# A change to a kernel

A Trainium2 kernel in raw Bass. Each change is traced through the code before it is run; then its result is given, and at the end why.

## The inputs

From the reference program:

~~~python
D_MODEL = 1024
BATCH = 1
SEQ = 128
DEPTH = 2
DEC_BATCH = 1
DEC_SEQ = 128
PAST_LEN = 128
GRID_W = 64
N_EVEN = (DEPTH + 1) // 2
N_ODD = DEPTH // 2
MLA_HEADS = 8
QK_NOPE = 64
QK_ROPE = 32
QK_HEAD = QK_NOPE + QK_ROPE
V_HEAD = 64
Q_LORA = 256
KV_LORA = 128
ROPE_THETA = 10000.0
MLA_WIDTH = MLA_HEADS * V_HEAD
SC_GROUPS = 8
SC_WIDTH = D_MODEL // 2
SC_KERNEL = 3
IN0_WIDTH = Q_LORA + KV_LORA + QK_ROPE + 3 * SC_WIDTH
IN0_SPLITS = (Q_LORA, Q_LORA + KV_LORA, Q_LORA + KV_LORA + QK_ROPE,
              Q_LORA + KV_LORA + QK_ROPE + SC_WIDTH, Q_LORA + KV_LORA + QK_ROPE + 2 * SC_WIDTH)
CONF_KERNEL = 31
D_FF = 2816
N_EXPERTS = 8
TOP_K = 2
D_FF_EXPERT = 3584
Q_BLOCK = 128
EPS = 1e-6
kernel_name = "hybrid_mla_shortconv_conformer_moe_dit_step"
~~~

The reference program's inputs, by name, type and shape:

~~~text
x_prompt: float32 [1, 128, 1024]
x_sample: float32 [1, 128, 1024]
cache_ckv: float32 [1, 1, 128, 128]
cache_kpe: float32 [1, 1, 128, 32]
c: float32 [1, 1024]
c_ctx: float32 [1024]
ada_w: float32 [2, 1024, 6144]
ada_b: float32 [2, 6144]
norm_mix: float32 [2, 1024]
norm_ffn: float32 [2, 1024]
w_in: float32 [1, 1024, 1952]
q_a_norm: float32 [1, 256]
w_qb: float32 [1, 256, 768]
kv_a_norm: float32 [1, 128]
w_kvb: float32 [1, 128, 1024]
q_norm: float32 [1, 96]
k_norm: float32 [1, 96]
w_sc: float32 [1, 3, 512]
w_o: float32 [1, 1024, 1024]
ffn_gu: float32 [1, 1024, 5632]
ffn_down: float32 [1, 2816, 1024]
conv_pw1: float32 [1, 1024, 2048]
conv_pw1_b: float32 [1, 2048]
conv_dw: float32 [1, 31, 1024]
conv_dw_b: float32 [1, 1024]
conv_ln_g: float32 [1, 1024]
conv_ln_b: float32 [1, 1024]
conv_pw2: float32 [1, 1024, 1024]
conv_pw2_b: float32 [1, 1024]
router: float32 [1, 1024, 8]
moe_gu: float32 [1, 8, 1024, 7168]
moe_down: float32 [1, 8, 3584, 1024]
~~~

## The kernel

This version passes the check below. Parts that the changes do not touch are left out, as marked.

~~~python
import concourse.bass as bass
from concourse import mybir
from contextlib import ExitStack
F32 = mybir.dt.float32
F32R = mybir.dt.float32r
I32 = mybir.dt.int32
ALU = mybir.AluOpType
ACT = mybir.ActivationFunctionType
AX = mybir.AxisListType.X
P = 128
D = 1024
KT = D // P
KH = KT // 2
TILES = 2
TOK = TILES * P
HEADS, NOPE, ROPE, VH = 8, 64, 32, 64
QK = NOPE + ROPE
Q_LORA, KV_LORA = 256, 128
SC = 512
# ... lines 20 to 22 left out
D_FF, D_FFE, EXPERTS = 2816, 3584, 8
UNIT = 256
UC = UNIT // P
EPS = 1e-6
SCALE = float(QK) ** -0.5
# ... lines 28 to 34 left out
C_ID, C_BEFORE, C_ONES, C_IOTA = 0, P, 2 * P, 3 * P
# ... lines 36 to 99 left out
STREAM = {p: n for n, p in enumerate(ORDER)}
DIRECT = [p for p in ORDER if p[0] == "ada"]
SPLIT = [p for p in ORDER if p[0] != "ada"]
NUM = {p: n for n, p in enumerate(SPLIT)}
DNUM = {p: n for n, p in enumerate(DIRECT)}
N_DENSE = len(ORDER)
N_SPLIT = len(SPLIT)
UNITS_E = D_FFE // UNIT
STREAM_E = ffn_stream(UNITS_E)
NUM_E = {p: n for n, p in enumerate(STREAM_E)}
# ... lines 110 to 115 stand in the diff
def build(nc, t, outs):
    ctx = ExitStack()
    with ctx:
        def sb(name, shape, dt=F32, where=None):
            return (where or ctx).enter_context(nc.sbuf_tensor(name, shape, dt))
        ring = ExitStack()
        raw = sb("raw", [P, RAWS, PIECE], where=ring)
        ring.close()
# ... lines 124 to 129 left out
        ph = ExitStack()
        upH = sb("upH", [P, 2, UC, TOK], F32R, where=ph)
        upL = sb("upL", [P, 2, UC, TOK], F32R, where=ph)
        ph.close()
        ph = ExitStack()
        vTpad = sb("vTpad", [P, SCC, TILES, P + 2], where=ph)
        ph.close()
        sb("up_space", [P, 4 * UC * TOK])
        ph = ExitStack()
        gate = sb("gate", [P, TILES, D], where=ph)
        xrow = sb("xrow", [P, TILES, D], where=ph)
        tokH = sb("tokH", [P, TILES, D], F32R, where=ph)
        tokL = sb("tokL", [P, TILES, D], F32R, where=ph)
        outH = sb("outH", [P, D], F32R, where=ph)
        outL = sb("outL", [P, D], F32R, where=ph)
        eact = sb("eact", [P, 2, UNIT], where=ph)
        pick = sb("pick", [P, TILES, 2 * P], where=ph)
        pickR = sb("pickR", [P, TILES, 2 * P], F32R, where=ph)
        backR = sb("backR", [P, TILES, P], F32R, where=ph)
        route = sb("route", [P, EXPERTS, 4], where=ph)
        rt = sb("rt", [P, 16, TILES, EXPERTS], where=ph)
        ecol = sb("ecol", [P, 4], where=ph)
        gcol = sb("gcol", [P, 4], where=ph)
        flag = sb("flag", [1, 1], I32, where=ph)
        ph.close()
        ph = ExitStack()
        qT = sb("qT", [QK, TILES, HEADS, P], where=ph)
        kT = sb("kT", [QK, 3, HEADS, P], where=ph)
        work = sb("work", [P, 4 * HEADS * QK], where=ph)
        vals = sb("vals", [P, 3, HEADS, VH], where=ph)
        gbT = sb("gbT", [P, SCC, TOK], where=ph)
        zq = sb("zq", [P, 2, TOK], where=ph)
        zc = sb("zc", [P, 3, P], where=ph)
        zp = sb("zp", [P, TOK], where=ph)
        kpe = sb("kpe", [P, 3, ROPE], where=ph)
        kpe_t = sb("kpe_t", [P, 3, ROPE], where=ph)
        rope_t = sb("rope_t", [P, HEADS, ROPE], where=ph)
        rope_tab = sb("rope_tab", [P, 4, ROPE], where=ph)
        ph.close()
        ph = ExitStack()
        act = sb("act", [P, 2, UC, TOK], where=ph)
        ph.close()
        ph = ExitStack()
        sb("row_space", [P, 2 * TILES * D], where=ph)
        uT = sb("uT", [P, KT, TILES, P + 2 * PAD], where=ph)
        sg = sb("sg", [P, UC, TILES, P], where=ph)
# ... lines 176 to 181 stand in the diff
        cond = sb("cond", [P, KT, 32])
        mod = sb("mod", [P, 2, 6, KT, 2])
        aff = sb("aff", [P, KT, 2])
        gate_b = sb("gate_b", [P, 512])
        lgT = sb("lgT", [EXPERTS, TOK])
# ... lines 187 to 193 stand in the diff
        hid4 = hid[:, :, :].rearrange("p k (t n) -> p k t n", t=TILES)
        xhat = hid[:, :, :].rearrange("p k n -> p (k n)").rearrange("p (t d) -> p t d", t=TILES)
        heads_raw = work[:, 0:2 * HEADS * QK].rearrange("p (s h d) -> p s h d", s=2, h=HEADS)
        heads_sq = work[:, 2 * HEADS * QK:4 * HEADS * QK].rearrange("p (s h d) -> p s h d", s=2, h=HEADS)
        prob_c = work[:, 0:HEADS * P].rearrange("p (h n) -> p h n", h=HEADS)
        prob_l = work[:, HEADS * P:3 * HEADS * P].rearrange("p (h n) -> p h n", h=HEADS)
# ... lines 200 to 208 left out
        def S(name):
            if name not in sems:
                sems[name] = ctx.enter_context(nc.semaphore(name))
            return sems[name]
# ... lines 213 to 219 left out
            def do(self, ins, name):
                self.eng.wait_ge(S(name), self.mark(ins, name))
# ... lines 222 to 245 left out
            return v[:, :, u * UNIT:(u + 1) * UNIT], v[:, :, ff + u * UNIT:ff + (u + 1) * UNIT]
        def col_part(w, kh, c0, cw):
            return w.rearrange("(h k p) n -> h p k n", p=P, k=KH)[kh][:, :, c0:c0 + cw]
        def product(eng, *piece):
            eng.wait_ge(S("piece_used"), NUM[piece] + 1)
        def wide_bank(m):
# ... lines 252 to 257 stand in the diff
            def load(n, piece):
                slot = n % RAWS
                arrived = S(f"raw_in{slot}")
                if n >= RAWS:
                    last = ORDER[n - RAWS]
                    if last in DNUM:
# ... lines 264 to 267 left out
                if kind in ("ffn", "pw1") and piece[1] != "d":
                    w, ff = (t["ffn_gu"][0], D_FF) if kind == "ffn" else (t["conv_pw1"][0], D)
                    dst = w_slot(raw, slot, (KH, 2, UNIT))
                    g, u = gu_parts(w, ff, piece[2], "ab".index(piece[1]))
                    sp.dma_start(dst[:, :, 0, :], g).then_inc(arrived, 16)
                    sp.dma_start(dst[:, :, 1, :], u).then_inc(arrived, 16)
                    return
                if kind == "ffn":
                    dst = w_slot(raw, slot, (UC, D))
                    src = t["ffn_down"][0].rearrange("(u c p) n -> u p c n", p=P, c=UC)[piece[2]]
                elif kind == "ada":
                    (l, q), k = divmod(piece[1], 3), piece[2]
                    dst = raw[:, slot, :]
                    src = t["ada_w"][l][k * P:(k + 1) * P, q * GROUP:(q + 1) * GROUP]
                elif kind == "win":
                    dst = w_slot(raw, slot, (KH, SC))
                    src = col_part(t["w_in"][0], piece[2], W_CHUNK[piece[1]], SC)
                elif kind == "qb":
                    dst = w_slot(raw, slot, (2, HEADS * QK))
                    src = t["w_qb"][0].rearrange("(k p) n -> p k n", p=P)
                elif kind == "kvb":
                    dst = w_slot(raw, slot, (1, D))
                    src = t["w_kvb"][0].rearrange("(k p) n -> p k n", p=P)
                else:
                    w = t["w_o"][0] if kind == "wo" else t["conv_pw2"][0]
                    dst = w_slot(raw, slot, (KH, 512))
                    src = col_part(w, piece[2], piece[1] * 512, 512)
                sp.dma_start(dst, src).then_inc(arrived, 16)
            for n, piece in enumerate(ORDER):
                load(n, piece)
            def expert_load(e, first, i, free):
                slot = (first + i) % RAWS
                free()
                sp.dma_start(raw[:, slot, :], t["moe"][bass.ds(e, 1), i]).then_inc(S(f"raw_in{slot}"), 16)
            def experts(passes):
                first, split = N_DENSE + passes * EXPERTS * PER_E, N_SPLIT + passes * EXPERTS * PER_E
# ... lines 304 to 309 left out
                lead = RAWS if passes == 0 else 0
                for i in range(lead):
                    expert_load(0, first, i, lambda: dense_free(i))
                for i in range(lead, PER_E if lead else 0):
                    expert_load(0, first, i, lambda: sp.wait_ge(S("piece_used"), split + i - RAWS + 1))
                def loads(e):
                    for i in range(PER_E):
                        expert_load(e, first, i,
                                    lambda: sp.wait_ge(S("piece_used"), e * PER_E + (split + i - RAWS + 1)))
                if passes:
# ... lines 320 to 325 left out
            def write_out(passes):
                for i, (h, tt) in enumerate([(h, tt) for h in range(2) for tt in range(TILES)]):
                    cols = slice(h * 512, (h + 1) * 512)
                    sp.wait_ge(S("y_ready"), 4 * passes + i + 1)
                    sp.dma_start(outs[tt][0][:, cols], xrow[:, tt, cols]).then_inc(S("y_out"), 16)
                sp.wait_ge(S("y_out"), 64 * (passes + 1))
# ... lines 332 to 343 left out
        def expert_value(first, i):
            slot = (first + i) % RAWS
            within = 16 * sum(1 for m in range(i + 1) if (first + m) % RAWS == slot)
            per = 16 * (PER_E // RAWS)
            passes = (first - N_DENSE) // (EXPERTS * PER_E)
            return slot_total(slot) + passes * EXPERTS * per + within, per
        @block.gpsimd
        def _(pool):
            st = Steps(pool)
            st.do(pool.memset(small[:, 0:8], -0.5), "exponent")
            def inverse_root(c0, cw):
                pool.wait_ge(S("ms_ready"), st.n.get("rstd_ready", 0) + 1)
                st.mark(pool.tensor_tensor(small[:, c0:c0 + cw], small[:, c0:c0 + cw], small[:, 0:cw], ALU.pow),
# ... lines 357 to 366 left out
            for half, p0 in enumerate((64, 96)):
                src = t["ada_b"][1:2, 5 * D + half * 512:5 * D + (half + 1) * 512]
# ... lines 369 to 377 left out
            st.mark(pool.tensor_tensor(
                xT[:, :, :].rearrange("p k (t n) -> p (k t) n", t=TILES),
                xT[:, :, :].rearrange("p k (t n) -> p (k t) n", t=TILES),
                cat(pw2_gb[:, :, :]).unsqueeze(2).to_broadcast([P, KT * TILES, P]), ALU.add), "x_biased")
            inverse_root(NORM_C, 2)
            pool.wait_ge(S("gate_row"), 2)
            for half, p0 in enumerate((64, 96)):
                pool.dma_start(gate_d[:, half * 512:(half + 1) * 512], gate_b[p0:p0 + TILES, :]).then_inc(S("gate_kept"), 16)
            pool.wait_ge(S("gate_kept"), 32)
            for tt in range(TILES):
                pool.dma_start(gate[:, tt, :], gate_d[tt:tt + 1, :].partition_broadcast(P)).then_inc(S("gate_in"), 16)
# ... lines 389 to 394 stand in the diff
            st = Steps(a)
            a.dma_start(par[:, :], t["params"]).then_inc(S("par_in"), 16)
            a.dma_start(const[:, :], t["table"]).then_inc(S("const_in"), 16)
            for h in range(2):
                a.dma_start(xT[:, h * KH:(h + 1) * KH, :], t["x"][:, h * KH:(h + 1) * KH, :]).then_inc(S(f"x_in{h}"), 16)
            a.dma_start(zc[:, 2, :], t["cache_ckv"]).then_inc(S("cache_in"), 16)
            a.dma_start(kpe[:, 2, :], t["cache_kpe"]).then_inc(S("cache_in"), 16)
            def high_part(n, w=PIECE):
# ... lines 403 to 406 left out
                a.activation(high[:, n % SPLITS, 0:w], raw[:, m % RAWS, 0:w], ACT.Copy).then_inc(S("high_ready"), 1)
# ... lines 408 to 421 left out
            def hidden_high(i, k):
                a.wait_ge(S("hid_ctx"), KT * i + k + 1)
                a.wait_ge(S("hid_lat"), KT * i + k + 1)
                st.mark(a.activation(hidH[:, k, :], hid[:, k, :], ACT.Copy), "n_high")
# ... lines 426 to 446 left out
            st.mark(a.activation(cat(zq[:, :, :]), bank[:, 0, :], ACT.Copy), "z_out")
            st.mark(a.activation(cat(zc[:, 0:2, :]), bank[:, 1, 0:TOK], ACT.Copy), "z_out")
            st.mark(a.activation(zp[0:ROPE, :], bank[0:ROPE, 1, TOK:2 * TOK], ACT.Copy), "z_out")
# ... lines 450 to 452 left out
            st.mark(a.activation(upH[:, 0, :, :], zq[:, :, :], ACT.Copy), "lat_high")
            a.wait_ge(S("ckv_ready"), 1)
            a.wait_ge(S("cache_in"), 32)
            st.mark(a.activation(cat(upH[:, 1, :, :])[:, 0:3 * P], cat(zc[:, :, :]), ACT.Copy), "lat_high")
            product(a, "win", 2, 1)
            for h in range(2):
                st.mark(a.activation(cat(gcT[:, 2 * h:2 * h + 2, :]), bank[:, 4 + h, :], ACT.Copy), "gc_ready")
# ... lines 460 to 463 left out
            def square_heads(i):
# ... lines 465 to 468 left out
                elif i == 1:
                    product(a, "qb")
                elif i < 4:
# ... lines 472 to 481 left out
            def values_out(j):
# ... lines 483 to 486 left out
                st.mark(a.activation(vals[:, j], kv_heads(j)[:, :, NOPE:], ACT.Copy), "vals_ready")
            def head_transposes_out(i):
                dst = qT[:, i] if i < 2 else kT[:, i - 2]
                g = COLS["head_gain"][0] + (0, 1, 2, 3, 2)[i]
                for half in range(2):
                    a.wait_ge(S("heads_T"), 2 * i + half + 1)
                    st.mark(a.activation(cat(dst[:, half * 4:half * 4 + 4, :]), bank[0:QK, 7, :], ACT.Copy,
# ... lines 494 to 512 left out
            for h in range(HEADS):
                st.mark(a.activation(prob_c[:, h, :], bank[:, h // 4, (h % 4) * P:(h % 4 + 1) * P], ACT.Exp,
                                     bias=small[:, MAX_C + h:MAX_C + h + 1], scale=SCALE,
                                     accum_out=small[:, SUM_C + h:SUM_C + h + 1]), "exp_c")
            a.wait_ge(S("max_ready"), 2)
            for h in range(HEADS):
                m, s = MAX_C + HEADS + h, SUM_C + HEADS + h
                st.mark(a.activation(prob_l[:, h, :], bank[:, 2 + h // 2, (h % 2) * 256:(h % 2 + 1) * 256], ACT.Exp,
                                     bias=small[:, m:m + 1], scale=SCALE, accum_out=small[:, s:s + 1]), "exp_l")
            def probabilities_out(g):
# ... lines 523 to 525 left out
                st.mark(a.activation(cat(probT[:, g % 2]), bank[:, 4 + g % 2, :], ACT.Copy), "probT_ready")
# ... lines 527 to 530 left out
            for h in range(2):
                st.mark(a.activation(cat(gbT[:, 2 * h:2 * h + 2, :]), bank[:, h, :], ACT.Copy), "gb_ready")
# ... lines 533 to 535 left out
            st.mark(a.activation(hidH[:, 4:8, :], hid[:, 4:8, :], ACT.Copy), "sc_high")
# ... lines 537 to 539 left out
            for tt in range(TILES):
                a.wait_ge(S("pv_group"), 2 if tt == 0 else 6)
                st.mark(a.activation(hidH[:, 0:4, tt * P:(tt + 1) * P],
                                     bank[:, 2 + tt, :].rearrange("p (c n) -> p c n", c=4), ACT.Copy), "at_high")
# ... lines 544 to 555 left out
            for u in range(FFN_UNITS):
# ... lines 557 to 567 left out
                st.mark(a.activation(cat(upH[:, u % 2]), cat(act[:, u % 2]), ACT.Copy), "ffn_high")
# ... lines 569 to 594 left out
            for k in range(DVE_TILES, KT):
                for j in range(TAPS):
# ... lines 597 to 599 left out
                    st.mark(a.activation(diag[:, i % DIAGS, :], ident, ACT.Copy,
# ... lines 601 to 608 left out
            a.activation(small[0:1, 151:152], const[0:1, 0:1], ACT.Silu)
            for p in range(4):
# ... lines 611 to 615 left out
                for k in (2 * p, 2 * p + 1):
                    a.wait_ge(S("ln_silu"), k + 1)
                    st.mark(a.activation(hidH[:, k, :], hid[:, k, :], ACT.Copy), "ln_high")
            named("pw2", 1, 0)
            named("pw2", 1, 1)
            def first_expert(kind, u):
# ... lines 622 to 625 left out
                a.activation(high[:, m % SPLITS, :], raw[:, n % RAWS, :], ACT.Copy).then_inc(S("high_ready"), 1)
# ... lines 627 to 634 left out
            st.mark(a.activation(lgT[:, :], bank[0:EXPERTS, 6, 0:TOK], ACT.Copy), "logits_out")
            for tt in range(TILES):
                a.wait_ge(S("tok_T"), tt + 1)
                st.mark(a.activation(tokH[:, tt, :], cat(bank[:, 2 * tt:2 * tt + 2, :]), ACT.Copy), "tok_high")
            def experts(first, split, passes):
                ge = passes * EXPERTS
                def picked(e):
                    a.wait_ge(S("pick_ready"), e + (ge + 1))
                    a.activation(pickR[:, :, 0:P], pick[:, :, 0:P], ACT.Copy).then_inc(S("pickR_ready"), 1)
                def pair_picked(q):
                    a.wait_ge(S("pick_ready"), 2 * q + 2)
                    a.activation(pickR[:, :, :], pick[:, :, :], ACT.Copy).then_inc(S("pickR_ready"), 2)
                def pair_gather_out(q):
                    for part, dst in enumerate((hidH, hidL)):
                        for g in range(4):
                            a.wait_ge(S("gathered"), 8 * q + 4 * part + g + 1)
                            a.activation(cat(dst[:, 2 * g:2 * g + 2, :]), bank[:, (6, 7, 0, 1)[g], :],
                                         ACT.Copy).then_inc(S("slot_ready"), 1)
                def gather_out(e):
                    for part, dst in enumerate((slotH, slotL)):
                        for kh in range(2):
                            i = 2 * part + kh
                            a.wait_ge(S("gathered"), e * 4 + (4 * ge + i + 1))
                            a.activation(dst[:, kh * KH:(kh + 1) * KH, :],
                                         bank[:, (6, 0)[part] + kh, :].rearrange("p (k n) -> p k n", k=KH),
                                         ACT.Copy).then_inc(S("slot_ready"), 1)
                def part(e, kind, u):
# ... lines 662 to 665 left out
                    a.wait_ge(S("piece_used"), e * PER_E + (m - SPLITS + 1))
                    a.activation(high[:, m % SPLITS, :], raw[:, n % RAWS, :], ACT.Copy).then_inc(S("high_ready"), 1)
                def silu(e, u):
                    a.wait_ge(S("piece_used"), e * PER_E + (split + NUM_E[("b", u)] + 1))
                    a.activation(eact[:, u % 2, :], bank[:, u % 2, 0:UNIT], ACT.Silu).then_inc(S("e_silu"), 1)
                def act_high(e, w):
                    a.wait_ge(S("e_T"), e * UNITS_E + (ge * UNITS_E + w + 1))
                    if w >= 2:
                        a.wait_ge(S("piece_used"), e * PER_E + (split + NUM_E[("d", w - 2)] + 1))
                    a.activation(upH[:, w % 2, :, 0:P], bank[:, 2 + w % 2, 0:UNIT].rearrange(
                        "p (c n) -> p c n", c=UC), ACT.Copy).then_inc(S("e_high"), 1)
                def parts(e, i0, i1, last=True):
                    for i in range(i0, i1):
                        if i < PER_E:
                            part(e, *STREAM_E[i])
                        elif not last:
                            part(e + 1, *STREAM_E[i - PER_E])
                def body(e, last):
                    for u in range(1, UNITS_E):
# ... lines 685 to 692 stand in the diff
                            picked(e + 1)
                        if u == 7 and not last and not passes and e % 2:
                            pair_picked((e + 1) // 2)
                    parts(e, ahead(UNITS_E - 1), PER_E + 2, last)
                    act_high(e, UNITS_E - 1)
                    if not last and passes:
                        gather_out(e + 1)
                    if not last and not passes and e % 2:
                        pair_gather_out((e + 1) // 2)
                    parts(e, PER_E + 2, PER_E + LEAD - 1, last)
                    for h in range(2):
                        if h:
# ... lines 705 to 711 stand in the diff
                        silu(e + 1, 0)
                def row_out(tt):
                    a.wait_ge(S("x_T"), tt + 1)
                    st.mark(a.activation(xrow[:, tt, :], cat(bank[:, 4:6, :]), ACT.Copy), "x_row")
                if passes:
                    parts(0, 0, LEAD)
                    picked(0)
                    gather_out(0)
                else:
# ... lines 721 to 723 left out
                    parts(0, 3, 4)
                    row_out(1)
                    a.wait_ge(S("top2_diff"), 1)
                    st.mark(a.activation(small[:, 2:4], small[:, 0:2], ACT.Exp), "top2_exp")
                    parts(0, 4, LEAD - 1)
                silu(0, 0)
                if not passes:
                    parts(0, LEAD - 1, LEAD)
                if passes:
# ... lines 733 to 741 left out
            with a.If(most > P):
                experts(N_DENSE + EXPERTS * PER_E, N_SPLIT + EXPERTS * PER_E, 1)
        @block.vector
        def _(v):
# ... lines 746 to 754 left out
            def root_mean(src, n):
                st.mark(v.tensor_scalar(small[:, NORM_C:NORM_C + TILES], src, 1.0 / n, EPS, ALU.mult, ALU.add),
                        "ms_ready")
            def norm_sums_read(i):
                v.wait_ge(S("norm_sum"), i + 1)
                root_mean(tile_sums(7, 0), D)
# ... lines 761 to 765 left out
            def gain_scale(i):
# ... lines 767 to 769 left out
                st.do(v.scalar_tensor_tensor(aff[:, :, :], mod[:, l, 3 * w + 1], 1.0, g, ALU.add, ALU.mult),
                      "aff_ready")
            def modulate_context(i, k):
                l, w = i // 2, i % 2
                v.wait_ge(S("t_ready"), 4 * i + k // 2 + 1)
                st.mark(v.tensor_scalar(hid4[:, k, 0, :], hid4[:, k, 0, :], aff[:, k, 0:1], mod[:, l, 3 * w, k, 0:1],
                                        ALU.mult, ALU.add), "hid_ctx")
# ... lines 777 to 797 left out
            def mod_out(g):
# ... lines 799 to 801 left out
                for w in range(2):
                    b0 = COLS["ada_b"][0] + (6 * l + 2 * q + w) * KT
                    bias = par[:, b0:b0 + KT].rearrange("p (h j) -> p h j", h=2).unsqueeze(3).to_broadcast([P, 2, 4, 2])
                    dst = mod[:, l, 2 * q + w].rearrange("p (h j) c -> p h j c", h=2)
                    st.do(v.tensor_tensor(dst, src[:, 2 * w:2 * w + 2], bias, ALU.add), "ada_out")
# ... lines 807 to 814 left out
            def squares_added(i, p):
                v.wait_ge(S("sq"), 4 * i + p + 1)
                st.do(v.tensor_tensor(hid[:, 0:2, :], hid[:, 0:2, :], hid[:, 2 * p:2 * p + 2, :], ALU.add),
                      "sq_added")
            def squares_folded():
                st.do(v.tensor_tensor(hid[:, 0, :], hid[:, 0, :], hid[:, 1, :], ALU.add), "sq_folded")
            def residual(i, between={}):
                l, vec = ((0, 2), (0, 5), (1, 2))[i]
                for p in range(4):
# ... lines 824 to 831 left out
                    for m in (2 * p, 2 * p + 1):
                        b, c0 = pw2_bank(m) if i == 2 else wide_bank(m)
                        for tt in range(TILES):
                            xs = xT[:, m, tt * P:(tt + 1) * P]
                            last = m % 2 and tt == TILES - 1
                            st.mark(v.scalar_tensor_tensor(xs, bank[:, b, c0 + tt * P:c0 + (tt + 1) * P],
                                                           mod[:, l, vec, m, tt:tt + 1], xs, ALU.mult, ALU.add),
# ... lines 839 to 860 left out
            st.mark(v.tensor_scalar(small[:, LAT_C:LAT_C + 2], tile_sums(7, 0), 1.0 / Q_LORA, EPS, ALU.mult, ALU.add),
# ... lines 862 to 994 left out
            for j in range(3):
                for c in range(SCC):
                    w0 = COLS["w_sc"][0] + j * SCC + c
                    src, dst = vTpad[:, c, :, j:j + P], hid4[:, 4 + c, :, :]
# ... lines 999 to 1057 left out
            def glu(u):
                b0 = 2 - 2 * (u % 2)
                v.wait_ge(S("sg_ready"), UC * (u + 1))
                for c in range(UC):
                    k = u * UC + c
                    b = COLS["pw1_b"][0] + k
                    st.mark(v.scalar_tensor_tensor(
                        uT[:, k, :, PAD:PAD + P],
                        bank[:, b0, c * TOK:(c + 1) * TOK].rearrange("p (t n) -> p t n", t=TILES), par[:, b:b + 1],
                        sg[:, c], ALU.add, ALU.mult), "glu_ready")
                v.wait_ge(S("glu_ready"), UC * (u + 1))
            def conv_taps(ks, j0, j1):
                for j in range(j0, j1):
                    for k in ks:
                        dst = hid4[:, k, :, :]
                        src = uT[:, k, :, j:j + P]
                        w = taps[:, j * KT + k:j * KT + k + 1]
                        if j == 0:
                            b = COLS["dw_b"][0] + k
                            st.mark(v.tensor_scalar(dst, src, w, par[:, b:b + 1], ALU.mult, ALU.add), "conv_part")
                        else:
                            v.wait_ge(S("conv_part"), st.n["conv_part"] + 1 - len(ks))
                            st.mark(v.scalar_tensor_tensor(dst, src, w, dst, ALU.mult, ALU.add), "conv_part")
# ... lines 1081 to 1104 left out
            for k in range(KT):
                st.mark(v.scalar_tensor_tensor(hid[:, k, :], bank[:, 7, 0:TOK], -1.0 / D, hid[:, k, :], ALU.mult,
                                               ALU.add), "centred")
            v.wait_ge(S("ln_ssum"), 1)
            root_mean(tile_sums(4, 0), D)
# ... lines 1110 to 1117 left out
            def gate_row():
                v.wait_ge(S("ada4_ready"), 6)
                v.wait_ge(S("gate_bias"), 64)
                for p0 in (64, 96):
                    st.mark(v.tensor_tensor(gate_b[p0:p0 + 2, :], gate_b[p0:p0 + 2, :], ada4[p0:p0 + 2, :], ALU.add),
# ... lines 1123 to 1143 left out
            LG, M1, EQ, MASK1, LG2, MASK2, G, M, BACK, POS = range(10)
            r = lambda i: rt[:, i]
            iota8 = const[:, C_IOTA:C_IOTA + EXPERTS].unsqueeze(1).to_broadcast([P, TILES, EXPERTS])
            def wide(c0):
                return small[:, c0:c0 + TILES].unsqueeze(2).to_broadcast([P, TILES, EXPERTS])
            logits = bank[:, 7, 0:TILES * EXPERTS].rearrange("p (t e) -> p t e", t=TILES)
            iota_back = r(BACK)[:, 0].unsqueeze(1).to_broadcast([P, TILES, EXPERTS])
            st.do(v.tensor_scalar(r(BACK)[:, 0], const[:, C_IOTA:C_IOTA + EXPERTS], -float(EXPERTS), None, ALU.add),
                  "route_part")
            def first_of_max(src, c_max, c_idx, out):
                st.do(v.tensor_reduce(small[:, c_max:c_max + TILES], src, AX, ALU.max), "route_part")
                st.do(v.tensor_tensor(r(EQ), src, wide(c_max), ALU.is_equal), "route_part")
                st.do(v.scalar_tensor_tensor(r(EQ), r(EQ), -float(EXPERTS), iota8, ALU.mult, ALU.add), "route_part")
                st.do(v.tensor_reduce(small[:, c_idx:c_idx + TILES], r(EQ), AX, ALU.min), "route_part")
                st.do(v.tensor_tensor(r(out), iota_back, wide(c_idx), ALU.is_equal), "route_part")
# ... lines 1159 to 1163 left out
            first_of_max(logits, 8, 12, MASK1)
            st.do(v.scalar_tensor_tensor(r(LG2), r(MASK1), -3.0e38, logits, ALU.mult, ALU.add), "route_part")
            first_of_max(r(LG2), 10, 12, MASK2)
            st.do(v.tensor_tensor(r(M), r(MASK1), r(MASK2), ALU.add), "chosen")
            st.do(v.tensor_tensor(small[:, 0:2], small[:, 10:12], small[:, 8:10], ALU.subtract), "top2_diff")
            token_low(0)
            v.wait_ge(S("slots"), 1)
            pos = bank[:, 6, 0:TILES * EXPERTS].rearrange("p (t e) -> p t e", t=TILES)
            st.do(v.scalar_tensor_tensor(r(POS), pos, 1.0, r(M), ALU.add, ALU.mult), "route_part")
# ... lines 1173 to 1178 stand in the diff
                st.do(v.tensor_tensor(small[:, 6:8], small[:, 2:4], small[:, 4:6], ALU.mult), "route_part")
                st.do(v.tensor_tensor(r(MASK1), r(MASK1), wide(4), ALU.mult), "route_part")
                st.do(v.tensor_tensor(r(MASK2), r(MASK2), wide(6), ALU.mult), "route_part")
                st.do(v.tensor_tensor(r(G), r(MASK1), r(MASK2), ALU.add), "route_part")
                st.do(v.tensor_copy(route[:, 0:EXPERTS, 2:4].rearrange("p e t -> p t e"), r(G)), "route_part")
                st.do(v.tensor_copy(flag[0:1, 0:1], small[0:1, 14:15]), "flag_ready")
            def experts(first, split, passes):
                ge = passes * EXPERTS
                def pick_of(e):
                    def count(m):
                        return e * 3 + (3 * ge + m)
                    v.tensor_copy(ecol[:, 0:2], route[:, bass.ds(e, 1), 0:2].rearrange("p a b -> p (a b)")
                                  ).then_inc(S("ecol_ready"), 1)
                    v.wait_ge(S("ecol_ready"), count(1))
                    v.tensor_scalar(ecol[:, 0:2], ecol[:, 0:2], -float(passes * P), None, ALU.add).then_inc(
# ... lines 1194 to 1199 left out
                    v.wait_ge(S("pick_ready"), e + (ge + 1))
# ... lines 1201 to 1209 left out
                def part(e, kind, u):
                    i = NUM_E[(kind, u)]
                    n, m = first + i, split + i
                    v.wait_ge(S("high_ready"), e * PER_E + (m + 1))
                    v.tensor_tensor(low[:, n % RAWS, :], raw[:, n % RAWS, :],
                                    high[:, m % SPLITS, :].bitcast(F32), ALU.subtract).then_inc(S("low_ready"), 1)
                def up(e, u):
                    v.wait_ge(S("e_silu"), e * UNITS_E + (ge * UNITS_E + u + 1))
                    v.tensor_tensor(eact[:, u % 2, :], eact[:, u % 2, :], bank[:, u % 2, UNIT:2 * UNIT],
                                    ALU.mult).then_inc(S("e_act"), 1)
                def act_low(e, w):
                    v.wait_ge(S("e_high"), e * UNITS_E + (ge * UNITS_E + w + 1))
# ... lines 1222 to 1224 left out
                def parts(e, i0, i1, last=True):
                    for i in range(i0, i1):
                        if i < PER_E:
                            part(e, *STREAM_E[i])
                        elif not last:
                            part(e + 1, *STREAM_E[i - PER_E])
                def body(e, last):
                    for u in range(1, UNITS_E):
                        parts(e, ahead(u - 1), ahead(u), last)
# ... lines 1234 to 1249 stand in the diff
                        v.wait_ge(S("out_high"), e * 2 + (2 * ge + h + 1))
                        v.tensor_tensor(outL[:, h * 512:(h + 1) * 512], bank[:, 4 + h, :],
                                        outH[:, h * 512:(h + 1) * 512].bitcast(F32), ALU.subtract).then_inc(
                                            S("out_low"), 1)
# ... lines 1254 to 1282 stand in the diff
                        st.do(v.tensor_tensor(xrow[:, tt, :], xrow[:, tt, :], xhat[:, tt, :], ALU.add), "y_gated")
                if passes:
                    pick_of(0)
                    st.do(v.memset(xhat[:, :, :], 0.0), "y_cleared")
                    parts(0, 0, LEAD)
                    up(0, 0)
                else:
                    pick_pair(0)
                    st.do(v.tensor_reduce(small[:, 14:15], bank[:, 6, 16:16 + EXPERTS], AX, ALU.max), "slots_read")
                    token_low(1)
                    first_expert("a", 1)
                    parts(0, 3, LEAD - 1)
# ... lines 1295 to 1301 stand in the diff
                else:
                    for e in range(EXPERTS - 1):
                        body(e, False)
                body(EXPERTS - 1, True)
            experts(N_DENSE, N_SPLIT, 0)
            most = v.value_load(flag[0:1, 0:1], min_val=0, max_val=TILES * P)
            with v.If(most > P):
                experts(N_DENSE + EXPERTS * PER_E, N_SPLIT + EXPERTS * PER_E, 1)
        @block.tensor
        def _(pe):
# ... lines 1312 to 1356 left out
            def broadcast(b, c0, root, n, count):
                pe.wait_ge(S("rstd_ready"), count)
                for i in range(n):
                    last = pe.matmul(bank[:, b, c0 + i * P:c0 + (i + 1) * P],
                                     small[:, root + i:root + i + 1].to_broadcast([P, P]), ident, start=i == 0,
# ... lines 1362 to 1366 left out
            def chunk(piece, kk0, out_of, rows, by_tile, after, starts, between={}):
# ... lines 1368 to 1374 left out
                for m, k in order:
                    kk = kk0 + k
                    b, c0 = out_of(m)
                    if rows and m == 0:
                        rows(kk)
# ... lines 1380 to 1387 left out
            def split_ready(i):
                def rows(kk):
                    pe.wait_ge(S("n_low"), KT * i + kk + 1)
                return rows
# ... lines 1392 to 1629 left out
            for i, (k, j) in enumerate(cuts):
# ... lines 1631 to 1682 left out
            def x_transposed(tt):
                if tt:
                    pe.wait_ge(S("x_row"), tt)
# ... lines 1686 to 1691 left out
            M = 7
            before = const[:, C_BEFORE:C_BEFORE + P]
            pe.matmul(bank[:, 6, 0:EXPERTS], before, rt[:, M, 0], start=True, stop=True)
            pe.matmul(bank[:, 6, EXPERTS:2 * EXPERTS], ones, rt[:, M, 0], start=True, stop=False)
            pe.matmul(bank[:, 6, EXPERTS:2 * EXPERTS], before, rt[:, M, 1], start=False, stop=True)
            pe.matmul(bank[:, 6, 2 * EXPERTS:3 * EXPERTS], ones, rt[:, M, 0], start=True, stop=False)
            st.mark(pe.matmul(bank[:, 6, 2 * EXPERTS:3 * EXPERTS], ones, rt[:, M, 1], start=False, stop=True),
# ... lines 1699 to 1702 left out
            def experts(first, split, passes):
                ge = passes * EXPERTS
                def gather(e):
                    pe.wait_ge(S("pickR_ready"), e + (ge + 1))
                    for part, src in enumerate((tokH, tokL)):
# ... lines 1708 to 1717 left out
                def pair_gather(q):
                    pe.wait_ge(S("pickR_ready"), 2 * q + 2)
                    for part, src in enumerate((tokH, tokL)):
                        if part:
                            pe.wait_ge(S("tok_low"), TILES)
                        for g in range(4):
                            if part:
                                pe.wait_ge(S("slot_ready"), 8 * q + g + 1)
                            elif g == 2:
# ... lines 1727 to 1734 left out
                def half(e):
                    return 0 if passes else (e % 2) * P
                def ready(e, m):
                    pe.wait_ge(S("low_ready"), e * PER_E + (m + 1))
                def gate_up(e, u):
                    for kh, kind in enumerate("ab"):
# ... lines 1741 to 1748 left out
                def gate_up_first(e):
                    if passes:
                        pe.wait_ge(S("slot_ready"), e * 4 + (4 * ge + 4))
# ... lines 1752 to 1754 left out
                def e_T(e, u):
                    pe.wait_ge(S("e_act"), e * UNITS_E + (ge * UNITS_E + u + 1))
                    if u >= 2:
                        pe.wait_ge(S("e_low"), e * UNITS_E + (ge * UNITS_E + u - 1))
# ... lines 1759 to 1762 left out
                def e_down(e, u):
                    m = split + NUM_E[("d", u)]
                    ready(e, m)
                    pe.wait_ge(S("e_low"), e * UNITS_E + (ge * UNITS_E + u + 1))
                    end = u == UNITS_E - 1
                    order = [(c, h) for h in range(2) for c in range(UC)] if end else [(c, h) for c in range(UC) for h in range(2)]
                    for c, h in order:
                        last = mm3(bank[:, 4 + h, :], upH[:, u % 2, c, 0:P], upL[:, u % 2, c, 0:P],
                                   w_slot(high, m % SPLITS, (UC, D))[:, c, h * 512:(h + 1) * 512],
                                   w_slot(low, low_slot(m), (UC, D))[:, c, h * 512:(h + 1) * 512],
                                   u == 0 and c == 0, u == UNITS_E - 1 and c == UC - 1)
                        if end and h == 0 and c == UC - 1:
                            last.then_inc(S("half_down"), 1)
                    last.then_inc(S("piece_used"), 1)
                def body(e, last_expert):
# ... lines 1778 to 1795 stand in the diff
                    e_down(e, UNITS_E - 2)
# ... lines 1797 to 1805 stand in the diff
                                      start=True, stop=False)
# ... lines 1807 to 1813 stand in the diff
                    x_transposed(1)
                gate_up_first(0)
                if passes:
                    with pe.Fori(0, EXPERTS - 1) as e:
                        body(e, False)
                else:
# ... lines 1820 to 1825 left out
            with pe.If(most > P):
                experts(N_DENSE + EXPERTS * PER_E, N_SPLIT + EXPERTS * PER_E, 1)
DIRECT_NAMES = ["ada_w", "ada_b", "w_in", "w_qb", "w_kvb", "w_o", "ffn_gu", "ffn_down", "conv_pw1", "conv_pw2",
                ]
def constants():
# ... lines 1831 to 1840 left out
    for axis, pos in enumerate((i // grid_w, i % grid_w)):
        ang = pos[:, None].astype(np.float32) * inv[None, :]
        for s in range(2):
            d0 = (2 * axis + s) * nf
# ... lines 1845 to 1847 left out
        for tt in range(TILES):
# ... lines 1849 to 1854 left out
def parameters(inp):
# ... lines 1856 to 1860 left out
    cond = np.stack([columns(inp["c_ctx"]), columns(inp["c"][0])], axis=2)
    put("cond", cond.reshape(P, 2 * KT))
    put("gain", np.concatenate([columns(inp[n][l]) for l in range(2) for n in ("norm_mix", "norm_ffn")], axis=1))
# ... lines 1864 to 1880 left out
    put("head_gain", np.stack(heads, axis=1))
# ... lines 1882 to 1885 left out
def expert_pieces(gu, down):
    import numpy as np
    out = np.empty((EXPERTS, PER_E, P, PIECE), np.float32)
    for i, (kind, u) in enumerate(STREAM_E):
        if kind == "d":
            v = down[:, u * UNIT:(u + 1) * UNIT].reshape(EXPERTS, UC, P, D).transpose(0, 2, 1, 3)
        else:
            rows = gu[:, "ab".index(kind) * KH * P:("ab".index(kind) + 1) * KH * P].reshape(EXPERTS, KH, P, 2, D_FFE)
            v = rows[:, :, :, :, u * UNIT:(u + 1) * UNIT].transpose(0, 2, 1, 3, 4)
        out[:, i] = v.reshape(EXPERTS, P, PIECE)
    return out
def kernel(**inputs):
# ... lines 1898 to 1906 left out
    x = np.concatenate([inp["x_prompt"][0], inp["x_sample"][0]], axis=0)
# ... lines 1908 to 1910 left out
    t = {name: nc.dram_tensor(name, arr.shape, F32, kind="ExternalInput").ap() for name, arr in arrays.items()}
    shapes = [(1, P, D), (1, P, D), (KV_LORA, P), (ROPE, P)]
    outs = [nc.dram_tensor(f"out{i}", s, F32, kind="ExternalOutput").ap() for i, s in enumerate(shapes)]
# ... lines 1914 to 1917 left out
~~~

## The check

Each version is built for the chip and then run in the instruction-level simulator with its race detector on. The run must end, and the outputs must be finite and agree with the reference within bounds. A version can fail by a data race, a semaphore race, a deadlock, NaN or inf, wrong values, a read of memory that it has not written, or a refusal by the build. The simulator fills memory that was never written with NaN and refuses most reads of bytes that still belong to an earlier tile.

## Change 1, to the kernel above

~~~diff
--- before.py
+++ after.py
@@ -110,6 +110,7 @@
 PER_E = len(STREAM_E)
 assert PER_E % RAWS == 0 and PER_E % SPLITS == 0
 LEAD = 6
+KEPT = EXPERTS - 1
 def ahead(u):
     return 3 * u + 4 if u else LEAD
 W_CHUNK = {0: 0, 1: Z0, 2: Z0 + SC, 3: Z0 + 2 * SC}
@@ -176,6 +177,10 @@
         sq = sb("sq", [P, KT, TOK], where=ph)
         diag = sb("diag", [P, DIAGS, P], where=ph)
         ph.close()
+        ph = ExitStack()
+        sb("gathered_space", [P, 4 * TILES * D], where=ph)
+        kept = sb("kept", [P, 2, D], where=ph)
+        ph.close()
         sb("phase_space", [P, PHASE])
         const = sb("const", [P, C_END])
         par = sb("par", [P, NPAR])
@@ -187,7 +192,9 @@
         pw2_gb = sb("pw2_gb", [P, KT, 2])
         ada4 = sb("ada4", [P, 512])
         small = sb("small", [P, 160])
+        row_index = sb("row_index", [P, 2, TILES], I32)
         gate_d = nc.dram_tensor("gate_rows", (TILES, D), F32).ap()
+        rows_d = nc.dram_tensor("expert_rows", (KEPT * P + 1, D), F32).ap()
         bank = ctx.enter_context(nc.psum_tensor("bank", [P, 8, 512], F32))
         ident = const[:, C_ID:C_ID + P]
         ones = const[:, C_ONES:C_ONES + P]
@@ -252,6 +259,8 @@
             return (4, 5, 0, 1)[m // 2], (m % 2) * TOK
         def pw2_bank(m):
             return m // 2, (m % 2) * TOK
+        def kept_rows(e):
+            return kept[:, e % 2, :]
         block = ctx.enter_context(nc.Block())
         @block.sync
         def _(sp):
@@ -389,6 +398,22 @@
             pool.wait_ge(S("tok_T"), TILES)
             pool.wait_ge(S("logits"), 1)
             st.mark(pool.memset(xhat[:, :, :], 0.0), "y_part")
+            pool.wait_ge(S("y_part"), 1)
+            pool.dma_start(rows_d[KEPT * P:KEPT * P + 1, :], xhat[0:1, 0, :]).then_inc(S("zero_row"), 16)
+            for e in range(KEPT):
+                pool.wait_ge(S("out_high"), 2 * e + 2)
+                pool.dma_start(rows_d[e * P:(e + 1) * P, :], kept_rows(e)).then_inc(S(f"rows_kept{e % 2}"), 16)
+            pool.wait_ge(S("zero_row"), 16)
+            pool.wait_ge(S("rows_kept0"), 64)
+            pool.wait_ge(S("rows_kept1"), 48)
+            pool.wait_ge(S("index_ready"), 1)
+            for j in range(2):
+                if j:
+                    pool.wait_ge(S("y_gated"), 2 * TILES)
+                for tt in range(TILES):
+                    pool.indirect_dma_start(xhat[:, tt, :], None, rows_d[:, :],
+                                            bass.IndirectOffsetOnAxis(ap=row_index[:, j, tt:tt + 1], axis=0)
+                                            ).then_inc(S("rows_in"), 16)
             pool.wait_ge(S("state_out"), 32)
         @block.scalar
         def _(a):
@@ -685,8 +710,8 @@
                         parts(e, ahead(u - 1), ahead(u), last)
                         silu(e, u)
                         act_high(e, u - 1)
-                        if u == 5:
-                            a.wait_ge(S("back_T"), e + (ge + 1))
+                        if u == 5 and (last or passes):
+                            a.wait_ge(S("back_T"), e + 2 if passes else 1)
                             a.activation(cat(backR[:, :, :]), bank[:, 6, 0:TILES * P], ACT.Copy).then_inc(
                                 S("back_ready"), 1)
                         if u == 7 and not last and passes:
@@ -705,7 +730,13 @@
                             a.wait_ge(S("piece_used"), e * PER_E + (split + PER_E))
                         else:
                             a.wait_ge(S("half_down"), e + (ge + 1))
-                        a.activation(outH[:, h * 512:(h + 1) * 512], bank[:, 4 + h, :], ACT.Copy).then_inc(
+                        if not passes and last and not h:
+                            a.wait_ge(S("rows_kept0"), 64)
+                            a.wait_ge(S("rows_kept1"), 48)
+                        elif not passes and not h and e >= 2:
+                            a.wait_ge(S(f"rows_kept{e % 2}"), 16 * (e // 2))
+                        dst = outH if last or passes else kept_rows(e)
+                        a.activation(dst[:, h * 512:(h + 1) * 512], bank[:, 4 + h, :], ACT.Copy).then_inc(
                             S("out_high"), 1)
                     if not last:
                         parts(e, PER_E + LEAD - 1, PER_E + LEAD, last)
@@ -1173,6 +1204,17 @@
             st.do(v.tensor_scalar(route[:, 0:EXPERTS, 0:2].rearrange("p e t -> p t e"), r(POS), -1.0, None, ALU.add),
                   "route_part")
             def gate_values():
+                rows, kept = rt[:, 10], rt[:, 11]
+                st.do(v.scalar_tensor_tensor(rows, iota8, float(P), r(POS), ALU.mult, ALU.add), "route_part")
+                st.do(v.tensor_scalar(rows, rows, -float(KEPT * P + 1), None, ALU.add), "route_part")
+                st.do(v.tensor_scalar(kept, r(POS), float(P), None, ALU.is_le), "route_part")
+                st.do(v.tensor_tensor(rows, rows, kept, ALU.mult), "route_part")
+                st.do(v.memset(rows[:, :, KEPT:EXPERTS], 0.0), "route_part")
+                for j, mask in enumerate((MASK1, MASK2)):
+                    st.do(v.tensor_tensor(kept, rows, r(mask), ALU.mult), "route_part")
+                    st.do(v.tensor_reduce(small[:, 8 + 2 * j:10 + 2 * j], kept, AX, ALU.add), "route_part")
+                st.do(v.tensor_scalar(small[:, 8:12], small[:, 8:12], float(KEPT * P), None, ALU.add), "route_part")
+                st.do(v.tensor_copy(row_index[:, :, :].rearrange("p j t -> p (j t)"), small[:, 8:12]), "index_ready")
                 v.wait_ge(S("top2_exp"), 1)
                 st.do(v.tensor_scalar(small[:, 4:6], small[:, 2:4], 1.0, None, ALU.add), "route_part")
                 st.do(v.reciprocal(small[:, 4:6], small[:, 4:6]), "route_part")
@@ -1234,16 +1276,22 @@
                         up(e, u)
                         act_low(e, u - 1)
                         if u == 5 and not last and passes:
-                            v.wait_ge(S("back_T"), e + (ge + 1))
+                            v.wait_ge(S("back_T"), e + 2)
                             pick_of(e + 1)
                         if u == 5 and not last and not passes and e % 2:
-                            v.wait_ge(S("back_T"), e + 1)
+                            v.wait_ge(S("pickR_ready"), e + 1)
                             pick_pair((e + 1) // 2)
-                        if last and 7 <= u <= 10:
-                            earlier_experts(passes, u - 7)
+                        if last and passes and 7 <= u <= 10:
+                            earlier_experts(u - 7)
+                        if last and not passes and 3 <= u <= 10:
+                            kept_experts(u - 3)
                     parts(e, ahead(UNITS_E - 1), PER_E + 2, last)
                     act_low(e, UNITS_E - 1)
                     parts(e, PER_E + 2, PER_E + LEAD - 1, last)
+                    if not passes and not last:
+                        parts(e, PER_E + LEAD - 1, PER_E + LEAD, last)
+                        up(e + 1, 0)
+                        return
                     v.tensor_copy(gcol[:, :], route[:, bass.ds(e, 1), :].rearrange("p a b -> p (a b)")
                                   ).then_inc(S("gcol_ready"), 1)
                     for h in range(2):
@@ -1254,29 +1302,39 @@
                     if not last:
                         parts(e, PER_E + LEAD - 1, PER_E + LEAD, last)
                         up(e + 1, 0)
-                    v.wait_ge(S("gcol_ready"), e + (ge + 1))
+                    v.wait_ge(S("gcol_ready"), e + 2 if passes else 1)
                     for h in range(2):
                         for tt in range(TILES):
                             i = 2 * h + tt
                             cols = slice(h * 512, (h + 1) * 512)
                             ys, xs = xhat[:, tt, cols], xrow[:, tt, cols]
-                            v.wait_ge(S("scattered"), e * 4 + (4 * ge + i + 1))
+                            v.wait_ge(S("scattered"), e * 4 + (i + 5) if passes else i + 1)
                             if last:
                                 v.scalar_tensor_tensor(ys, bank[:, 4 + h + 2 * tt, :], gcol[:, 2 + tt:3 + tt], gate[:, tt, cols],
                                                        ALU.mult, ALU.mult).then_inc(S("y_part"), 1)
-                                v.wait_ge(S("y_part"), e * 4 + (4 * ge + i + 2))
+                                v.wait_ge(S("y_part"), e * 4 + (i + 6) if passes else i + 2)
                                 v.tensor_tensor(xs, xs, ys, ALU.add).then_inc(S("y_ready"), 1)
                             else:
                                 v.scalar_tensor_tensor(ys, bank[:, 4 + h + 2 * tt, :], gcol[:, 2 + tt:3 + tt], ys, ALU.mult,
                                                        ALU.add).then_inc(S("y_part"), 1)
-                    v.wait_ge(S("y_part"), e * 4 + (4 * ge + 5))
-                def earlier_experts(passes, step):
+                    v.wait_ge(S("y_part"), e * 4 + 9 if passes else 5)
+                def kept_experts(step):
+                    j, tt, add = step // 4, step // 2 % 2, step % 2
+                    if step == 0:
+                        v.wait_ge(S("gate_in"), 32)
+                        v.wait_ge(S("x_row"), TILES)
+                    if tt == 0 and not add:
+                        v.wait_ge(S("rows_in"), 32 * (j + 1))
+                    if add:
+                        st.do(v.tensor_tensor(xrow[:, tt, :], xrow[:, tt, :], xhat[:, tt, :], ALU.add), "y_gated")
+                    else:
+                        c = 4 + 2 * j + tt
+                        st.do(v.scalar_tensor_tensor(xhat[:, tt, :], xhat[:, tt, :], small[:, c:c + 1], gate[:, tt, :],
+                                                     ALU.mult, ALU.mult), "y_gated")
+                def earlier_experts(step):
                     tt = step // 2
                     if step % 2 == 0:
                         if step == 0:
-                            v.wait_ge(S("gate_in"), 32)
-                            v.wait_ge(S("x_row"), TILES)
-                        if passes and step == 0:
                             v.wait_ge(S("y_out"), 64)
                         st.do(v.tensor_tensor(xhat[:, tt, :], xhat[:, tt, :], gate[:, tt, :], ALU.mult), "y_gated")
                     else:
@@ -1295,7 +1353,6 @@
                     up(0, 0)
                     parts(0, LEAD - 1, LEAD)
                     gate_values()
-                    v.wait_ge(S("y_part"), 1)
                 if passes:
                     with v.Fori(0, EXPERTS - 1) as e:
                         body(e, False)
@@ -1778,18 +1835,19 @@
                     for u in range(1, UNITS_E):
                         gate_up(e, u)
                         e_T(e, u - 1)
-                        if u == 2:
-                            pe.wait_ge(S("y_part"), e * 4 + (4 * ge + 1))
+                        if u == 2 and passes:
+                            pe.wait_ge(S("y_part"), e * 4 + 5)
+                        elif u == 2 and e:
+                            pe.wait_ge(S("out_high"), 2 * e)
                         if u >= 2:
                             e_down(e, u - 2)
-                        if u == 3:
+                        if u == 3 and (last_expert or passes):
                             for tt in range(TILES):
                                 last = pe.transpose(bank[:, 6, tt * P:(tt + 1) * P], pick[:, tt, half(e):half(e) + P], ident)
                             last.then_inc(S("back_T"), 1)
                     e_T(e, UNITS_E - 1)
-                    if not last_expert:
-                        pe.wait_ge(S("back_ready"), e + (ge + 1))
                     if not last_expert and passes:
+                        pe.wait_ge(S("back_ready"), e + 2)
                         gather(e + 1)
                     if not last_expert and not passes and e % 2:
                         pair_gather((e + 1) // 2)
@@ -1797,9 +1855,11 @@
                     e_down(e, UNITS_E - 1)
                     if not last_expert:
                         gate_up_first(e + 1)
-                    pe.wait_ge(S("back_ready"), e + (ge + 1))
+                    if not passes and not last_expert:
+                        return
+                    pe.wait_ge(S("back_ready"), e + 2 if passes else 1)
                     for h in range(2):
-                        pe.wait_ge(S("out_low"), e * 2 + (2 * ge + h + 1))
+                        pe.wait_ge(S("out_low"), e * 2 + (h + 3) if passes else h + 1)
                         for tt in range(TILES):
                             b = 4 + h + 2 * tt
                             pe.matmul(bank[:, b, :], backR[:, tt, :], outH[:, h * 512:(h + 1) * 512],
@@ -1807,7 +1867,7 @@
                             pe.matmul(bank[:, b, :], backR[:, tt, :], outL[:, h * 512:(h + 1) * 512],
                                       start=False, stop=True).then_inc(S("scattered"), 1)
                 if passes:
-                    pe.wait_ge(S("y_part"), 4 * ge + 1)
+                    pe.wait_ge(S("y_part"), 5)
                     gather(0)
                 else:
                     pair_gather(0)
~~~

### Trace

1. Hunks in order.
- `KEPT = 7`.
- Allocations: `sb("gathered_space", [P, 4 * TILES * D])` and `kept` [P,2,D] with `where=ph`.
- `row_index` [P,2,2] I32, and the DRAM tensor `rows_d` of 897 rows.
- `kept_rows(e)` gives slot e % 2.
- gpsimd: a zero row, seven stores (`rows_kept0/1`), four indirect gathers into `xhat` (`rows_in`).
- scalar: `back_T` only for the last expert or the second pass. Expert results go to `kept` or `outH`, with new waits.
- vector: index arithmetic in `rt[:, 10]` and `rt[:, 11]`, `index_ready`; an early return for kept experts; `kept_experts`; renumbered counts.
- tensor: bank 6 transposes and the scatter only for the last expert or the second pass, new `out_high` wait, renumbered counts.

2. Allocation. The helper is `(where or ctx).enter_context(nc.sbuf_tensor(...))`. The new line `sb("gathered_space", [P, 4 * TILES * D])` has no `where`, so it enters `ctx`, and `ph.close()` does not release it. Its size is 4 * 2 * 1024 = 8192 floats = 32768 bytes per partition, for the whole kernel. `kept` alone (8192 bytes) is released. The next line, `sb("phase_space", [P, PHASE])`, is unchanged. Does the new block merely occupy room that was already reserved?

3. Let B be the offset after `up_space`. `row_space` also lacks `where`, so it is permanent at B..B+4096 floats. `gathered_space` follows at B+4096..B+12288. `phase_space` formerly began at B+4096 and now begins at B+12288. `PHASE` is not in the diff, so everything after it moves up by 32 KiB. Growth is large, and a floor for the total is needed.

4. Floor for the phase area. The attention phase starts at B: `qT` 2048, `kT` 3072, `work` 3072, `vals` 1536, `gbT` 1024, `zq` 512, `zc` 384, `zp` 256, `kpe` 96, `kpe_t` 96, `rope_t` 256, `rope_tab` 128. The sum is 12480 floats, 49920 bytes. `row_space` plus `phase_space` had to cover this, or `const` and `par`, which are live throughout, would lie over `qT` and its neighbours. So `PHASE` is at least 8384 floats, and the area is now at least 49920 + 32768 = 82688 bytes.

5. Floor for the weight buffers. A piece is KH * 2 * UNIT = 2048 floats, 8192 bytes. `PER_E` is 14 units times 3 = 42, and the asserts make `RAWS` and `SPLITS` divide 42. In the second pass scalar runs `parts(0, 0, LEAD)` before `picked(0)`. Part m waits for `piece_used` at m - SPLITS + 1, and none of these pieces is used before the gather. With LEAD = 6, part 5 requires SPLITS >= 6. The raw pieces of these six parts are likewise all held: the vector writes `low[:, n % RAWS, :]`, which the tensor engine has not consumed, so RAWS >= 6. Even if `low` takes over the bytes of `raw` (the `ring` stack closes for reuse), `raw` and `high` need 12 * 8192 = 98304 bytes.

6. Other buffers live beside these: `up_space` is 2048 floats, 8192 bytes. `xT`, `hid`, `hidH` and `hidL` are [P, 8, 256] each, 8192 bytes apiece, 32768 together. May `hidH` or `hidL` lie inside the weight ring? `pair_gather_out` fills them while expert pieces stream, so no. May `hid` share with them? `xhat` is a view of `hid` and collects expert output at that time, so no. `xT` holds the residual across the phases.

7. Printed permanent small ones: `cond` 1024 bytes, `mod` 768, `aff` 64, `gate_b` 2048, `lgT` 1024, `pw2_gb` 64, `ada4` 2048, `small` 640, `row_index` 16, and `const` of more than 3 * 128 floats, above 1536. About 9.2 KB.

8. Sum: 82688 + 98304 + 8192 + 32768 + 9232 = 231184 bytes. A partition has 224 KiB active = 229376 bytes, and per the Trainium skill's SBUF page about 208 KiB = 212992 bytes is usable after the descriptor scratch. The floor exceeds both, with `par` not yet counted. Without the 32768 the floor is 198416, which fits, consistent with the passing kernel. The left-out lines 124 to 129 could alias one of the 8 KiB buffers, but even one such alias leaves 222992, above 212992. The suspicion holds.

9. If it did fit, where would `kept` lie? It starts at B+12288. The expert phase from B: `gate` to `tokL` end at 8192, `outH` and `outL` at 10240, `eact` 10752, `pick` 11264, `pickR` 11776, `backR` 12032, `route` 12064, `rt` 12320, then `ecol`, `gcol`, `flag`. So `kept[:, 0, 32:]` covers `ecol`, `gcol` and `flag`. Scalar would write expert 0's rows there after `flag_ready`, and `value_load(flag...)` runs after the experts. The flag would then be float bits. A second fault, met later. The waits of scalar before it writes `outH` on `rows_kept0` and `rows_kept1` suit a placement over `outH`, 4096 floats lower.

10. Store counts. Even experts 0, 2, 4, 6 give `rows_kept0` = 64; 1, 3, 5 give 48. Reuse at e=2 waits 16, at e=6 48. Each parity has its own semaphore and one store in flight, since the next is issued after `out_high`, which follows that wait. This closes.

11. Gathers. j=0 needs `rows_in` 32, j=1 needs 64. The second pair waits for `y_gated` at 2 * TILES = 4, the end of steps 0 to 3 in the order tt0 multiply, add, tt1 multiply, add. Closed. Pool's `out_high` for e=6 is 14; vector waits in body 7 at u=3, after it. No cycle.

12. Banks 4 and 5. The tensor engine's `e_down` for e at u=2 waits `out_high` at 2e, so the copies of e-1 are complete. Second pass counts: `back_T` is 1 after pass one, so e + 2; `scattered` 4, so e * 4 + i + 5; `out_low` 2, so e * 2 + h + 3; `y_part` 1 + 4 = 5. They agree.

13. Index range: `POS` 1..128 gives P * e + POS - 897 + 896 = 128e + POS - 1, within 0..895; others give 896, the zero row. Correct.

14. Ranking: the allocation excess comes when the kernel is built and precedes every run-time effect, including the overlap with `flag`. The forecast is a refusal by the build for lack of SBUF space.

Verdict before the run: the build refuses it (chance of passing: 8 in 100).

### Result

The version passed the check. It also gave the right result on a Trainium2 chip.

## Why change 1 passed

A near version failed with a semaphore race:

~~~text
SemaphoreRace: Activation (I-2860) waits for semaphore $131 rows_kept >= 16, which can be met by Pool (I-1388) (incremented it to 16) and also by Pool (I-1390) (incremented it to 32): on hardware the wait may pass after either.
~~~

From that version to this one:

~~~diff
--- before.py
+++ after.py
@@ -403,7 +403,8 @@
             for e in range(KEPT):
                 pool.wait_ge(S("out_high"), 2 * e + 2)
-                pool.dma_start(rows_d[e * P:(e + 1) * P, :], kept_rows(e)).then_inc(S("rows_kept"), 16)
+                pool.dma_start(rows_d[e * P:(e + 1) * P, :], kept_rows(e)).then_inc(S(f"rows_kept{e % 2}"), 16)
             pool.wait_ge(S("zero_row"), 16)
-            pool.wait_ge(S("rows_kept"), 16 * KEPT)
+            pool.wait_ge(S("rows_kept0"), 64)
+            pool.wait_ge(S("rows_kept1"), 48)
             pool.wait_ge(S("index_ready"), 1)
             for j in range(2):
@@ -730,6 +731,9 @@
                         else:
                             a.wait_ge(S("half_down"), e + (ge + 1))
-                        if not passes and not h and e >= 2:
-                            a.wait_ge(S("rows_kept"), 16 * (KEPT if last else e - 1))
+                        if not passes and last and not h:
+                            a.wait_ge(S("rows_kept0"), 64)
+                            a.wait_ge(S("rows_kept1"), 48)
+                        elif not passes and not h and e >= 2:
+                            a.wait_ge(S(f"rows_kept{e % 2}"), 16 * (e // 2))
                         dst = outH if last or passes else kept_rows(e)
                         a.activation(dst[:, h * 512:(h + 1) * 512], bank[:, 4 + h, :], ACT.Copy).then_inc(
~~~

The easiest place to break is the two-slot buffer `kept`. Scalar may refill slot `e % 2` only after Pool's store of expert e - 2 has finished reading it.

In the near version all stores added 16 to one `rows_kept`. The store of expert 1 waits only for `out_high`, so it can be in flight beside the store of expert 0. Scalar's wait for 16 could then be met by either, which is the message's pair I-1388 and I-1390. The rule comes from the message, and the Trainium skill's DMA page gives the chip's side: engines finish independently, so with two DMAs in flight on one semaphore a wait for less than their total can pass before the first has landed.

Here `S(f"rows_kept{e % 2}")` splits them. Scalar waits `16 * (e // 2)`: 16 at experts 2 and 3, 32 at 4 and 5, 48 at 6. Store e needs `out_high` at 2e + 2, which follows that wait, so each parity has one store in flight. The totals 64 and 48 cover four and three stores before `outH` is written and before the gathers. `rows_in` is shared by four gathers, two at a time, but awaited only at the full 32 and 64, and the second pair follows `y_gated` at 4.

The trace in hindsight. Step 2 failed first. It said that `gathered_space` has no `where`, but the diff prints `sb("gathered_space", [P, 4 * TILES * D], where=ph)`, so `ph.close()` releases it together with `kept`. Step 3 misread `row_space` in the same way; its line also ends in `where=ph`. Both only hold room inside their own stack, and `phase_space` begins at B before and after the change. Step 4 built on this: `PHASE` alone must cover the 12480 floats, and its floor for the area stays 49920 bytes instead of 82688. Step 8 failed with them. It asserted that the buffers cannot fit, and called the sum of 231184 bytes a floor. Its arithmetic adds up, but 32768 bytes of it are not there. Without them the trace's own sum is 198416, below 212992, and the only growth in SBUF is the 16 bytes of `row_index`, which that sum already counts. The build accepted the kernel.

Step 9 stated as fact that `kept` lies over `ecol`, `gcol` and `flag`. That used the same misreading. `kept` starts at B+8192 and ends at B+10240, which is exactly the room of `outH` and `outL` by the step's own list, so `ecol`, `gcol` and `flag` are not touched. This is why scalar waits for all seven stores before it writes `outH`; the step's last sentence saw the sign and did not follow it.

Step 10 was right and closed the real risk: "Each parity has its own semaphore and one store in flight". Steps 11 to 13 recount correctly. The verdict should have rested on these printed waits rather than on an estimated total.

To carry over. When a change stores from a double buffer by DMA, check that every increment which a reuse wait does not count is ordered after that wait or after the increments it counts; one store in flight per semaphore is enough for that. Before adding up space, read the `where` of every allocation: a spacer inside a closed stack sets an offset and reserves nothing afterwards.
